# A change to a kernel

A Trainium2 kernel in Tile for eight cores. Each change is traced through the code before it is run; then its result is given, and at the end why.

## The inputs

From the reference program:

~~~python
D_MODEL = 2048
BATCH = 1
SEQ = 512
DEPTH = 2
N_META = 16
N_MIXERS = 2
EPS = 1e-6
A_INNER = 2 * D_MODEL
A_HEADS = 8
A_HEAD_IN = A_INNER // A_HEADS
A_DV = A_HEAD_IN
A_DQK = A_HEAD_IN // 2
A_CONV = 4
A_CHUNK = 64
B_HEAD_DIM = 128
B_HEADS = D_MODEL // B_HEAD_DIM
B_INNER = B_HEADS * B_HEAD_DIM
B_QBLOCK = 128
N_A = (DEPTH + 1) // 2
N_B = DEPTH // 2
kernel_name = 'hybrid_mlstm_fox_meta'
_drawn_inputs = setup_float32
def setup_float32(seed: int = 0) -> dict:
    key = jax.random.key(0)
    ks = jax.random.split(key, 24)
    nrm = jax.random.normal
    f32 = jnp.float32
    x = nrm(ks[0], (BATCH, SEQ, D_MODEL), f32)
    meta_tokens = nrm(ks[1], (N_META, D_MODEL), f32)
    a_norm = 1.0 + 0.02 * nrm(ks[2], (N_A, D_MODEL), f32)
    a_w_in = nrm(ks[3], (N_A, D_MODEL, 3 * A_INNER), f32) * D_MODEL ** -0.5
    a_conv_w = nrm(ks[4], (N_A, A_CONV, A_INNER), f32) * A_CONV ** -0.5
    a_conv_b = 0.02 * nrm(ks[5], (N_A, A_INNER), f32)
    a_w_q = nrm(ks[6], (N_A, A_HEADS, A_HEAD_IN, A_DQK), f32) * A_HEAD_IN ** -0.5
    a_w_k = nrm(ks[7], (N_A, A_HEADS, A_HEAD_IN, A_DQK), f32) * A_HEAD_IN ** -0.5
    a_w_v = nrm(ks[8], (N_A, A_HEADS, A_HEAD_IN, A_DV), f32) * A_HEAD_IN ** -0.5
    gate_in = 2 * A_HEADS * A_DQK + A_HEADS * A_DV
    a_w_gate = nrm(ks[9], (N_A, gate_in, 2 * A_HEADS), f32) * gate_in ** -0.5
    b_in = 0.1 * nrm(ks[10], (N_A, A_HEADS), f32)
    b_fg = jnp.linspace(3.0, 6.0, A_HEADS, dtype=f32)[None, :] + 0.1 * nrm(ks[11], (N_A, A_HEADS), f32)
    a_b_gate = jnp.concatenate([b_in, b_fg], axis=-1)
    a_head_norm = 1.0 + 0.02 * nrm(ks[12], (N_A, A_INNER), f32)
    a_skip = 1.0 + 0.02 * nrm(ks[13], (N_A, A_INNER), f32)
    a_w_out = nrm(ks[14], (N_A, A_INNER, D_MODEL), f32) * A_INNER ** -0.5
    b_norm = 1.0 + 0.02 * nrm(ks[15], (N_B, D_MODEL), f32)
    b_w_in = nrm(ks[16], (N_B, D_MODEL, 4 * B_INNER + B_HEADS), f32) * D_MODEL ** -0.5
    b_b_f = 3.0 + 0.5 * nrm(ks[17], (N_B, B_HEADS), f32)
    b_q_norm = 1.0 + 0.02 * nrm(ks[18], (N_B, B_HEAD_DIM), f32)
    b_k_norm = 1.0 + 0.02 * nrm(ks[19], (N_B, B_HEAD_DIM), f32)
    b_w_out = nrm(ks[20], (N_B, B_INNER, D_MODEL), f32) * B_INNER ** -0.5
    final_norm = 1.0 + 0.02 * nrm(ks[21], (D_MODEL,), f32)
    return {'x': x, 'meta_tokens': meta_tokens,
            'a_norm': a_norm, 'a_w_in': a_w_in, 'a_conv_w': a_conv_w, 'a_conv_b': a_conv_b,
            'a_w_q': a_w_q, 'a_w_k': a_w_k, 'a_w_v': a_w_v, 'a_w_gate': a_w_gate, 'a_b_gate': a_b_gate,
            'a_head_norm': a_head_norm, 'a_skip': a_skip, 'a_w_out': a_w_out,
            'b_norm': b_norm, 'b_w_in': b_w_in, 'b_b_f': b_b_f, 'b_q_norm': b_q_norm,
            'b_k_norm': b_k_norm, 'b_w_out': b_w_out, 'final_norm': final_norm}
def setup_float32(seed=0):
    import zlib
    import numpy as np
    out = dict(_drawn_inputs(seed))
    spreads = {}
    factors = {'a_conv_b': 3.274,
     'a_head_norm': 5.773,
     'a_skip': 8.0,
     'b_norm': 8.0,
     'b_q_norm': 8.0,
     'b_k_norm': 8.0,
     'final_norm': 2.764}
    for name, (base, spread) in spreads.items():
        noise = np.random.default_rng([zlib.crc32(name.encode()), seed]).standard_normal(out[name].shape)
        drawn = base * np.exp(spread * noise) if base else spread * noise
        out[name] = __import__('jax').numpy.asarray(drawn.astype(out[name].dtype))
    for name, factor in factors.items():
        out[name] = (out[name] * factor).astype(out[name].dtype)
    return out
def setup_inputs():
    return {k: jnp.asarray(v).astype(jnp.bfloat16) for k, v in setup_float32(0).items()}
~~~

## The kernel

This version passes the check below. Parts that the changes do not touch are left out, as marked.

~~~python
import math
from concourse import bass, mybir
F32 = mybir.dt.float32
BF = mybir.dt.bfloat16
FH = mybir.dt.float16
ACT = mybir.ActivationFunctionType
ALU = mybir.AluOpType
GROUPS = [list(range(8))]
CORES = ("core_a", "core_b", "hbm")
N_META = 16
EPS = 1e-6
BIG = 1e30
T0 = [0, 272]
NT = [272, 256]
SG = [[(0, 128), (128, 128), (256, 16)], [(0, 128), (128, 128)]]
# ... lines 16 to 32 left out
def kernel(tc, ins, outs):
# ... lines 34 to 46 left out
    ):
        V, S, G, PE, SP = nc.vector, nc.scalar, nc.gpsimd, nc.tensor, nc.sync
        def t272():
            return tp.tile([128, 272], F32, name="s272", bufs=4)
        def t2():
            return tp.tile([128, 2, 272], F32, name="t2", bufs=3)
        def mm_bank():
            return pmm.tile([128, 512], F32, name="mm")
        def sm_bank():
            return ptr.tile([128, 512], F32, name="tr")
# ... lines 57 to 59 left out
        SP.dma_start(out=xs[:, 1, :], in_=x[0, 112:240, cs])
        SP.dma_start(out=xs[16:128, 0, :], in_=x[0, 0:112, cs])
        cs_s = bass.ds(S.partition_id() * 256, 256)
        S.dma_start(out=xs[0:16, 0, :], in_=meta[:, cs_s])
        S.dma_start(out=xs[0:16, 2, :], in_=x[0, 240:256, cs_s])
        SP.dma_start(out=xs[:, 3:5, :], in_=x[0, 256:512, cs].rearrange("(g p) f -> p g f", p=128))
# ... lines 66 to 68 left out
        id_b = cp.tile([128, 128], BF, name="id_b")
# ... lines 70 to 72 left out
        cw = [smallf[:, 16 + 4 * j:20 + 4 * j] for j in range(4)]
        cb = smallf[:, 32:36]
        hn = smallf[:, 36:40]
# ... lines 76 to 96 left out
        def use_small2():
            V.tensor_copy(smallf[:, 36:50], small[:, 36:50])
            V.scalar_tensor_tensor(qkw[:], smallf[:, 46:47], float(128 ** -0.5), smallf[:, 47:48], op0=ALU.mult, op1=ALU.mult)
        def wtile(name, k, f, tag=None):
            return wp.tile([128, k, f], BF, name=name, tag=tag or name)
# ... lines 102 to 114 left out
        mask_ts = cp.tile([128, 128], F32, name="mask_ts")
# ... lines 116 to 131 left out
        wA = [wtile(f"wA{i}", 16, 512, tag=f"T{i}") for i in range(3)]
# ... lines 133 to 151 left out
        fng = wp.tile([128, 256], BF, name="fng")
        wBt = [None, None]
        def load_wB(which):
            wBt[which] = wtile(f"wB{which}", 16, 512, tag=("T0", "T3")[which])
            for i, off in enumerate(((0, 2048), (4096, 6160))[which]):
                SP.dma_start(out=wBt[which][:, :, 256 * i:256 * i + 256], in_=wbi[:, bass.ds(pid * 256 + off, 256)].rearrange("(k p) f -> p k f", p=128))
        def wBs(w, k, a0, n):
            return wBt[w // 2][:, k, 256 * (w % 2) + a0:256 * (w % 2) + a0 + n]
        def load_rest():
# ... lines 161 to 167 left out
            SP.dma_start(out=gwr[:, 2:4, :], in_=wg[bass.ds(pid * 256 + 2048, 256), :].rearrange("(k p) f -> p k f", p=128))
            SP.dma_start(out=gwr[:, 4:8, :], in_=wg[bass.ds(pid * 512 + 4096, 512), :].rearrange("(k p) f -> p k f", p=128))
            SP.dma_start(
                out=bgb[:],
                in_=ins["a_b_gate"][0, :].rearrange("(a s) -> s a", a=2)[bass.ds(pid, 1), :].rearrange("s a -> (s a)").partition_broadcast(128),
                allow_slow_non_contiguous=True,
            )
            for c in range(2):
                SP.dma_start(out=wo[:, 16 * c:16 * c + 16, :], in_=ins["a_w_out"][0, 2048 * c:2048 * c + 2048, :].rearrange("(k p) f -> p k f", p=128))
            SP.dma_start(out=wfr[:], in_=wbi[bass.ds(pid * 256, 256), 6144:6160].rearrange("(k p) f -> p k f", p=128))
            SP.dma_start(out=fng[:], in_=ins["final_norm"][:].partition_broadcast(128))
            load_wB(1)
        bg = cp.tile([128, 2], F32, name="bg")
        gw = wp.tile([128, 8, 16], FH, name="gw")
        gwv = wp.tile([128, 4, 16], BF, name="gwv")
        def prep_gate():
            V.tensor_copy(
                gw[:, 0:4, :].rearrange("p k (s a) -> p k s a", a=2),
                gwr[:, 0:4, :].rearrange("p k (a s) -> p k s a", a=2),
            )
            V.tensor_copy(
                gwv[:].rearrange("p k (s a) -> p k s a", a=2),
                gwr[:, 4:8, :].rearrange("p k (a s) -> p k s a", a=2),
# ... lines 191 to 203 stand in the diff
                    PE.matmul(ps[:, et * 16:et * 16 + 16], wvT[:, dt, et * 128:et * 128 + 128], gwv[:, dt, :], start=dt == 0, stop=dt == 3)
            V.tensor_copy(gw[:, 4:8, :].rearrange("p k f -> p (k f)"), ps[:, 0:64])
        def rsqrt_ip(dst, src, scale=1.0, bias=None):
            S.activation(dst, src, ACT.Ln, bias=bias if bias is not None else 0.0, scale=scale)
            S.activation(dst, dst, ACT.Exp, scale=-0.5)
        def sigmoid_from(dst, tmp, src_f32):
            S.activation(tmp, src_f32, ACT.Exp, scale=-1.0)
            S.activation(tmp, tmp, ACT.Ln, bias=onec[:])
            S.activation(dst, tmp, ACT.Exp, scale=-1.0)
        def logsig(dst, src, bias_ap, n):
            t = t272()
            S.activation(t[:, 0:n], src, ACT.Abs, bias=bias_ap)
            S.activation(t[:, 0:n], t[:, 0:n], ACT.Exp, scale=-1.0)
            S.activation(t[:, 0:n], t[:, 0:n], ACT.Ln, bias=onec[:])
            V.tensor_scalar(dst, src, bias_ap, 0.0, op0=ALU.add, op1=ALU.min)
            V.tensor_tensor(dst, dst, t[:, 0:n], op=ALU.subtract)
        def diag_cols(dst, src, n):
            for i in range(n):
                scr = tp.tile([128, 128], F32, name="dg", bufs=3)
                V.tensor_tensor_reduce(out=scr[:], in0=src[:, 128 * i:128 * i + 128], in1=id_f[:], scale=1.0, scalar=0.0,
                                       op0=ALU.mult, op1=ALU.add, accum_out=dst[:, i:i + 1])
        xT = [None, None]
        xm, qT, kT, vA, acol, xc = [None] * 2, [None] * 2, [None] * 2, [None] * 2, [None] * 2, [None] * 2
        Bc, Mc, em, yg, so, sz = [None] * 2, [None] * 2, [None] * 2, [None] * 2, [None] * 2, [None] * 2
# ... lines 228 to 232 left out
        def a_xT(h):
            N = NT[h]
            if h == 0:
                V.memset(stx[:], 1.0)
                for g in range(5):
                    r = xt_rows[g]
                    scr = tp.tile([128, 256], BF, name="b272", bufs=5)
# ... lines 240 to 243 left out
                ps = ptr.tile([128, 1024], BF, name="tr")
# ... lines 245 to 252 left out
            xT[h] = ap.tile([128, 16, N], FH, name="xT", tag=f"xT{h}")
            outs_ = [xT[h][:], stxg[:]] if h == 0 else [xT[h][:]]
            with tc.collective(replica_groups=GROUPS, shared_outs=outs_, sems=len(outs_)) as cc:
                if h == 0:
                    inc1 = cc.remote_dma_broadcast_einops(stxg[:], stx[:], remote_sem=cc.sems[1], repeat="R p f -> S p R f")
                inc = cc.remote_dma_broadcast_einops(xT[h][:], xo[:, :, 0:N], remote_sem=cc.sems[0], repeat="R p t f -> S p (R t) f")
                cc.wait_inc(cc.sems[0], inc, acquire=[xT[h][:]])
                if h == 0:
                    cc.wait_inc(cc.sems[1], inc1, acquire=[stxg[:]])
        def a_rstd():
# ... lines 263 to 265 left out
            for h in range(2):
                ps = sm_bank()
                o = 0
                for g in tg[h]:
                    r = xt_rows[g]
                    dg = tp.tile([128, 128], F32, name="dg", bufs=3)
                    V.tensor_scalar(dg[0:r, 0:r], id_f[0:r, 0:r], ssq[0:r, g:g + 1], None, op0=ALU.mult)
                    PE.matmul(ps[:, o:o + r], ones_f[0:r, 0:128], dg[0:r, 0:r], start=True, stop=True)
                    o += r
                S.copy(rs_bc[:, T0[h]:T0[h] + NT[h]], ps[:, 0:NT[h]])
        def rs(h):
            return rs_bc[:, T0[h]:T0[h] + NT[h]]
        def a_xm_init(h):
            N, P = NT[h], NP[h]
            xm[h] = ap.tile([128, 4, 3 + 384], FH, name=f"xm{h}")
            if h == 0:
                V.memset(xm[h][:, :, 0:3], 0.0)
                V.memset(xm[h][:, :, 3 + N:3 + P], 0.0)
            xc[h] = ap.tile([128, 4, 272], FH, name=f"xc{h}")
            kT[h] = ap.tile([128, 2, 384], FH, name=f"kT{h}")
            qT[h] = ap.tile([128, 2, 272], FH, name=f"qT{h}")
            if P > N:
                V.memset(kT[h][:, :, N:P], 0.0)
            vA[h] = ap.tile([128, len(SG[h]), 512], FH, name=f"vA{h}")
# ... lines 290 to 301 stand in the diff
            V.tensor_copy(xm[1][:, :, 0:3], xm[0][:, :, 272:275])
        def a_xm_f(h, f):
            N = NT[h]
            ps = mm_bank()
# ... lines 306 to 340 stand in the diff
                for d in range(2):
                    ps = mm_bank()
                    for e in range(4):
                        PE.matmul(ps[:, 0:N], w_[:, e, d * 128:d * 128 + 128], xc[h][:, e, 0:N], start=e == 0, stop=e == 3)
                    S.copy(dst[:, d, 0:N], ps[:, 0:N])
        gr = [None] * 2
        def a_gates_send(h):
            N = NT[h]
            ps = sm_bank()
            srcs = [(4 + e, xm[h][:, e, 3:3 + N]) for e in range(4)]
            srcs += [(0, qT[h][:, 0, 0:N]), (1, qT[h][:, 1, 0:N]), (2, kT[h][:, 0, 0:N]), (3, kT[h][:, 1, 0:N])]
            for i, (c, r) in enumerate(srcs):
                PE.matmul(ps[0:16, 0:N], gw[:, c, :], r, start=i == 0, stop=i == 7)
            gs = ap.tile([16, 272], F32, name="gs", tag="den")
            V.tensor_copy(gs[:, 0:N], ps[0:16, 0:N])
            gr[h] = ap.tile([16, 272], F32, name=f"gr{h}")
            with tc.collective(replica_groups=GROUPS, shared_outs=[gr[h][:, 0:N]], sems=1) as cc:
                inc = cc.remote_dma_broadcast_einops(gr[h][:, 0:N], gs[:, 0:N], remote_sem=cc.sems[0], rearrange="R (S a) f -> S (R a) f")
                cc.wait_inc(cc.sems[0], inc, acquire=[gr[h][:, 0:N]])
        def a_v1(h, i):
            ps = mm_bank()
            for e in range(4):
                PE.matmul(ps[:, :], xm[h][:, e, 3 + 128 * i:3 + 128 * i + 128], wv[:, e, :], start=e == 0, stop=e == 3)
            S.copy(vA[h][:, i, :], ps[:, :])
        def a_gates_recv(h):
            N, P = NT[h], NP[h]
            ig = ap.tile([128, 384], F32, name="ig")
            lf = t272()
            psf, psi = sm_bank(), sm_bank()
            PE.matmul(psf[:, 0:N], sel2[:, 1, :], gr[h][:, 0:N], start=True, stop=True)
            PE.matmul(psi[:, 0:N], sel2[:, 0, :], gr[h][:, 0:N], start=True, stop=True)
            logsig(lf[:, 0:N], psf[:, 0:N], bg[:, 1:2], N)
            Bc[h] = ap.tile([128, 272], F32, name=f"Bc{h}")
            Mc[h] = ap.tile([128, 272], F32, name=f"Mc{h}")
            V.tensor_tensor_scan(Bc[h][:, 0:N], ones_f[:, 0:N], lf[:, 0:N], 0.0 if h == 0 else Bc[0][:, 271:272], op0=ALU.mult, op1=ALU.add)
            if P > N:
                V.memset(ig[:, N:P], 0.0)
            V.scalar_tensor_tensor(ig[:, 0:N], psi[:, 0:N], bg[:, 0:1], Bc[h][:, 0:N], op0=ALU.add, op1=ALU.subtract)
            V.tensor_tensor_scan(Mc[h][:, 0:N], ig[:, 0:N], ig[:, 0:N], 0.0 if h == 0 else Mc[0][:, 271:272], op0=ALU.max, op1=ALU.max)
            acol[h] = ap.tile([128, 4], F32, name=f"acol{h}")
            diag_cols(acol[h], ig, len(SG[h]))
# ... lines 382 to 388 left out
        def a_scores(h, gi):
            N = NT[h]
            if gi == 0:
                wts[h] = ap.tile([128, 5, 272], FH, name="wt")
            hh, i, s0, tl, diag = mix_groups(h)[gi]
            ps = sm_bank()
            for d in range(2):
                PE.matmul(ps[:, tl:N], kT[hh][:, d, s0:s0 + 128], qT[h][:, d, tl:N], start=d == 0, stop=d == 1)
            D = t272()
            lo = tl
            if diag:
                wd = min(128, N - tl)
                mk = tp.tile([128, 128], F32, name="dg", bufs=3)
                V.tensor_tensor(mk[:, 0:wd], Mc[h][:, tl:tl + wd], mask_st[:, 0:wd], op=ALU.add)
                S.activation(D[:, tl:tl + wd], mk[:, 0:wd], ACT.Exp, bias=acol[hh][:, i:i + 1], scale=-1.0)
                lo = tl + wd
            if lo < N:
                S.activation(D[:, lo:N], Mc[h][:, lo:N], ACT.Exp, bias=acol[hh][:, i:i + 1], scale=-1.0)
            V.scalar_tensor_tensor(wts[h][:, gi, tl:N], ps[:, tl:N], 0.0625, D[:, tl:N], op0=ALU.mult, op1=ALU.mult)
        us, dens = [None] * 2, [None] * 2
        def a_num(h):
# ... lines 410 to 412 left out
            em_ = ap.tile([128, 272], F32, name="em")
# ... lines 414 to 417 left out
            us[h] = u
            sq = [tp.tile([128, 272], BF, name="b272", bufs=5) for _ in range(4)]
            for dt in range(4):
                ps = mm_bank()
                for gi, (hh, i, s0, tl, diag) in enumerate(glist):
                    PE.matmul(ps[:, tl:N], vA[hh][:, i, dt * 128:dt * 128 + 128], wt[:, gi, tl:N], start=gi == 0, stop=gi == len(glist) - 1, skip_group_check=True)
                V.tensor_tensor(u[:, dt, 0:N], ps[:, 0:N], so[h][:, dt, 0:N], op=ALU.mult)
                S.activation(sq[dt][:, 0:N], u[:, dt, 0:N], ACT.Square)
            psd = sm_bank()
            for gi, (hh, i, s0, tl, diag) in enumerate(glist):
                PE.matmul(psd[:, tl:N], ones_b[:], wt[:, gi, tl:N], start=gi == 0, stop=gi == len(glist) - 1, skip_group_check=True)
            den = ap.tile([128, 272], F32, name="den")
            S.activation(den[:, 0:N], psd[:, 0:N], ACT.Square, scale=float(EPS ** 0.5))
            V.tensor_tensor(den[:, 0:N], den[:, 0:N], em_[:, 0:N], op=ALU.max)
            dens[h] = (den, sq)
        def a_fin(h):
            N = NT[h]
            den, sq = dens[h]
            u = us[h]
            pss = sm_bank()
            for dt in range(4):
                PE.matmul(pss[:, 0:N], ones_b[:], sq[dt][:, 0:N], start=dt == 0, stop=dt == 3)
# ... lines 440 to 451 stand in the diff
                inc = cc.remote_dma_broadcast_einops(yg[h][:], y[:, :, 0:N], remote_sem=cc.sems[0], repeat="R p t f -> S p (R t) f")
                cc.wait_inc(cc.sems[0], inc, acquire=[yg[h][:]])
        hg, hTs, aux, hws, hss = [None] * 2, [None] * 2, [None] * 2, [None] * 2, [None] * 2
        def a_out(h, j):
            N = NT[h]
# ... lines 457 to 463 stand in the diff
            for g in tg[h]:
                r = xt_rows[g]
                PE.matmul(ps[:, o:o + r], xs[0:r, g, j * 128:j * 128 + 128], id_b[0:r, 0:r], start=o == 0, stop=False, skip_group_check=True)
                o += r
            for k in range(32):
                PE.matmul(ps[:, 0:N], wo[:, k, j * 128:j * 128 + 128], yg[h][:, k, :], start=False, stop=k == 31, skip_group_check=True)
            V.tensor_scalar(hw[:, j, :], ps[:, 0:N], g_b[:, j:j + 1], None, op0=ALU.mult)
            S.activation(hs[:, j, :], ps[:, 0:N], ACT.Square)
            S.copy(hT[:, j, :], ps[:, 0:N])
        def a_out_send(h):
            N = NT[h]
            hw, hs = hws[h], hss[h]
            ps = sm_bank()
            for j in range(2):
                PE.matmul(ps[0:24, 0:N], wf24[:, j].rearrange("p s a -> p (s a)"), hw[:, j, :], start=j == 0, stop=False)
            for j in range(2):
                PE.matmul(ps[0:24, 0:N], ss24[:].rearrange("p s a -> p (s a)"), hs[:, j, :], start=False, stop=j == 1)
            ax = ap.tile([24, N], F32, name="ax", tag="den")
            V.tensor_copy(ax[:], ps[0:24, 0:N])
            hg[h] = ap.tile([128, 16, N], FH, name=f"hg{h}", tag=f"xT{h}")
            aux[h] = ap.tile([24, N], F32, name=f"aux{h}", tag=f"gr{h}")
            with tc.collective(replica_groups=GROUPS, shared_outs=[hg[h][:], aux[h][:]], sems=2) as cc:
                i1 = cc.remote_dma_broadcast_einops(hg[h][:], hw[:], remote_sem=cc.sems[1], repeat="R p t f -> S p (R t) f")
                i0 = cc.remote_dma_broadcast_einops(aux[h][:], ax[:], remote_sem=cc.sems[0], rearrange="R (S a) f -> S (R a) f")
                cc.wait_inc(cc.sems[1], i1, acquire=[hg[h][:]])
                cc.wait_inc(cc.sems[0], i0, acquire=[aux[h][:]])
        kB, vB, qB, zB, r2c = [None] * 2, [None] * 2, [None] * 2, [None] * 2, [None] * 2
        msbs, r2s = [None] * 2, [None] * 2
        def b_aux(h):
# ... lines 493 to 506 left out
            qB[h] = ap.tile([128, 2, 256], FH, name=f"qB{h}", tag=f"qT{h}")
            kB[h] = ap.tile([128, 2, 272], FH, name=f"kB{h}", tag=f"kT{h}")
            vB[h] = ap.tile([128, len(SG[h]), 256], BF, name=f"vB{h}", tag=f"xm{h}")
            zB[h] = ap.tile([128, 2, 256], BF, name=f"zB{h}", tag=f"so{h}")
# ... lines 511 to 535 left out
        def b_qkn(h, which, st_):
            N = NT[h]
            q0 = N - 256
            o, n = (0, N) if which == 1 else (q0, 256)
            pss, sqs = st_
            r = t2()[:, :, 0:n]
            for a in range(2):
                ps2 = sm_bank()
                PE.matmul(ps2[:, 0:n], ones_b[:], sqs[a][:, 0:n], start=True, stop=True)
                V.scalar_tensor_tensor(r[:, a, :], ps2[:, 0:n], 1.0 / 128, msbs[h][:, o:o + n], op0=ALU.mult, op1=ALU.add)
            rsqrt_ip(r, r)
            for a in range(2):
                if which == 1:
                    V.scalar_tensor_tensor(kB[h][:, a, 0:n], pss[a][:, 0:n], qkw[:], r[:, a, :], op0=ALU.mult, op1=ALU.mult)
                else:
                    V.tensor_tensor(qB[h][:, a, :], pss[a][:, 0:n], r[:, a, :], op=ALU.mult)
        def b_v(h):
            for i, (s0, sn) in enumerate(SG[h]):
                ps = mm_bank()
                for k in range(16):
                    PE.matmul(ps[0:sn, 0:256], hg[h][:, k, s0:s0 + sn], wBs(2, k, 0, 256), start=k == 0, stop=k == 15)
                S.activation(vB[h][0:sn, i, :], ps[0:sn, 0:256], ACT.Copy, scale=r2c[h][0:sn, i:i + 1])
        def b_z(h):
            N = NT[h]
            q0 = N - 256
            pr = t2()[:, :, 0:256]
            for a in range(2):
                ps = mm_bank()
                for k in range(16):
                    PE.matmul(ps[:, 0:256], wBs(3, k, a * 128, 128), hg[h][:, k, q0:N], start=k == 0, stop=k == 15)
                V.tensor_tensor(pr[:, a, :], ps[:, 0:256], r2s[h][:, q0:N], op=ALU.mult)
            sg = t2()[:, :, 0:256]
# ... lines 568 to 639 stand in the diff
            ps = mm_bank()
            for j in range(2):
# ... lines 642 to 724 stand in the diff
            b_qkn(0, 1, st_)
            b_v(0)
# ... lines 727 to 769 stand in the diff
~~~

## The check

Each version is built for the chip and then run in the instruction-level simulator with its race detector on. The run must end, and the outputs must be finite and agree with the reference within bounds. A version can fail by a data race, a semaphore race, a deadlock, NaN or inf, wrong values, a read of memory that it has not written, or a refusal by the build. The simulator fills memory that was never written with NaN and refuses most reads of bytes that still belong to an earlier tile. Tile gives a tile its slot at its first write; tiles of one tag take their slots in the order in which the code first writes them, while other ready work may be reordered; a deadlock over slots is found when the kernel is built.

## Change 1, to the kernel above

~~~diff
--- before.py
+++ after.py
@@ -191,13 +191,17 @@
             )
             V.tensor_copy(bg[:], bgb[:])
             V.tensor_copy(wf24[:, :, :, 0:2], wfr[:].rearrange("p k (s a) -> p k s a", a=2))
-        def fold_gate_v():
+        wvTs = []
+        def fold_T():
             wvT = ap.tile([128, 4, 512], BF, name="wvT", tag="u")
             for dt in range(4):
                 ps = ptr.tile([128, 1024], BF, name="tr")
                 for et in range(4):
                     PE.transpose(ps[:, et * 128:et * 128 + 128], wv[:, et, dt * 128:dt * 128 + 128], id_b[:])
                 V.tensor_copy(wvT[:, dt, :], ps[:, 0:512])
+            wvTs.append(wvT)
+        def fold_mm():
+            wvT = wvTs[0]
             ps = sm_bank()
             for et in range(4):
                 for dt in range(4):
@@ -290,12 +294,10 @@
             so[h] = ap.tile([128, 4, 272], FH, name=f"so{h}")
             if h == 0:
                 sz[h] = ap.tile([128, 4, 272], FH, name=f"sz{h}", tag="sz")
-        def a_xm0_mm():
-            banks = [mm_bank() for _ in range(4)]
-            for k in range(16):
+        def a_xm0_mm(banks, k0, k1):
+            for k in range(k0, k1):
                 for f in range(4):
                     PE.matmul(banks[f][:, 0:272], wA[0][:, k, f * 128:f * 128 + 128], xT[0][:, k, 0:272], start=k == 0, stop=k == 15)
-            return banks
         def a_xm0_evac(banks):
             for f in range(4):
                 V.tensor_tensor(xm[0][:, f, 3:3 + 272], banks[f][:, 0:272], rs(0), op=ALU.mult)
@@ -306,35 +308,53 @@
             for k in range(16):
                 PE.matmul(ps[:, 0:N], wA[0][:, k, f * 128:f * 128 + 128], xT[h][:, k, 0:N], start=k == 0, stop=k == 15)
             V.tensor_tensor(xm[h][:, f, 3:3 + N], ps[:, 0:N], rs(h), op=ALU.mult)
-        def a_conv2(h, fp):
-            N = NT[h]
-            c = t2()[:, :, 0:N]
-            for i in range(2):
-                f = 2 * fp + i
-                V.tensor_scalar(c[:, i, :], xm[h][:, f, 3:3 + N], cw[3][:, f:f + 1], cb[:, f:f + 1], op0=ALU.mult, op1=ALU.add)
-                for j in (2, 1, 0):
-                    V.scalar_tensor_tensor(c[:, i, :], xm[h][:, f, j:j + N], cw[j][:, f:f + 1], c[:, i, :], op0=ALU.mult, op1=ALU.add)
-            sg = t2()[:, :, 0:N]
+        scr_tiles, scr_next = [None] * 2, [0, 0]
+        def scr2(h):
+            n = (8, 4)[h]
+            if scr_tiles[h] is None:
+                scr_tiles[h] = ap.tile([128, n, 2, 272], F32, name=f"scr{h}", tag=("yg", "xT0")[h])
+            i = scr_next[h] % n
+            scr_next[h] += 1
+            return scr_tiles[h][:, i, :, 0:NT[h]]
+        cbuf, ozbuf = {}, {}
+        def a_conv_c(h, f):
+            N = NT[h]
+            if f % 2 == 0:
+                cbuf[h, f // 2] = scr2(h)
+            c = cbuf[h, f // 2][:, f % 2, :]
+            V.tensor_scalar(c, xm[h][:, f, 3:3 + N], cw[3][:, f:f + 1], cb[:, f:f + 1], op0=ALU.mult, op1=ALU.add)
+            for j in (2, 1, 0):
+                V.scalar_tensor_tensor(c, xm[h][:, f, j:j + N], cw[j][:, f:f + 1], c, op0=ALU.mult, op1=ALU.add)
+        def a_conv_s(h, fp):
+            c = cbuf[h, fp]
+            sg = scr2(h)
+            cbuf[h, fp] = (c, sg)
             sigmoid_from(sg, sg, c)
-            V.tensor_tensor(xc[h][:, 2 * fp:2 * fp + 2, 0:N], sg, c, op=ALU.mult)
-        def a_oz2(h, which, fp):
-            N = NT[h]
-            pr = t2()[:, :, 0:N]
-            for i in range(2):
-                f = 2 * fp + i
-                ps = mm_bank()
-                for k in range(16):
-                    PE.matmul(ps[:, 0:N], wA[which][:, k, f * 128:f * 128 + 128], xT[h][:, k, 0:N], start=k == 0, stop=k == 15)
-                V.tensor_tensor(pr[:, i, :], ps[:, 0:N], rs(h), op=ALU.mult)
-            if h == 1 and which == 2 and fp == 0:
+        def a_conv_x(h, fp):
+            c, sg = cbuf[h, fp]
+            V.tensor_tensor(xc[h][:, 2 * fp:2 * fp + 2, 0:NT[h]], sg, c, op=ALU.mult)
+        def a_oz(h, which, f):
+            N = NT[h]
+            if f % 2 == 0:
+                ozbuf[h, which, f // 2] = scr2(h)
+            ps = mm_bank()
+            for k in range(16):
+                PE.matmul(ps[:, 0:N], wA[which][:, k, f * 128:f * 128 + 128], xT[h][:, k, 0:N], start=k == 0, stop=k == 15)
+            V.tensor_tensor(ozbuf[h, which, f // 2][:, f % 2, :], ps[:, 0:N], rs(h), op=ALU.mult)
+        def a_oz_s(h, which, fp):
+            N = NT[h]
+            pr = ozbuf[h, which, fp]
+            if which == 1:
+                sigmoid_from(so[h][:, 2 * fp:2 * fp + 2, 0:N], pr, pr)
+            else:
+                sg = scr2(h)
+                ozbuf[h, which, fp] = (pr, sg)
+                sigmoid_from(sg, sg, pr)
+        def a_oz_x(h, fp):
+            if h == 1 and fp == 0:
                 sz[1] = ap.tile([128, 4, 272], FH, name="sz1", tag="sz")
-            d = (so if which == 1 else sz)[h][:, 2 * fp:2 * fp + 2, 0:N]
-            if which == 1:
-                sigmoid_from(d, pr, pr)
-            else:
-                sg = t2()[:, :, 0:N]
-                sigmoid_from(sg, sg, pr)
-                V.tensor_tensor(d, sg, pr, op=ALU.mult)
+            pr, sg = ozbuf[h, 2, fp]
+            V.tensor_tensor(sz[h][:, 2 * fp:2 * fp + 2, 0:NT[h]], sg, pr, op=ALU.mult)
         def a_qk(h):
             N = NT[h]
             for w_, dst in ((wq, qT[h]), (wk, kT[h])):
@@ -440,12 +460,21 @@
             r = ap.tile([128, 272], F32, name="rn", tag="em")
             V.scalar_tensor_tensor(r[:, 0:N], pss[:, 0:N], 1.0 / 512, den[:, 0:N], op0=ALU.mult, op1=ALU.add)
             rsqrt_ip(r[:, 0:N], r[:, 0:N])
+            dens[h] = r
+        def a_fin_b(h):
+            N = NT[h]
+            r, u = dens[h], us[h]
             y = ap.tile([128, 4, 272], FH, name="y", tag="yA")
+            sxs = []
             for dt in range(4):
                 sx = tp.tile([128, 272], FH, name="b272", bufs=5)
                 V.tensor_scalar(sx[:, 0:N], xc[h][:, dt, 0:N], sk[:, dt:dt + 1], None, op0=ALU.mult)
+                sxs.append(sx)
+            for dt in range(4):
                 V.tensor_tensor(u[:, dt, 0:N], u[:, dt, 0:N], r[:, 0:N], op=ALU.mult)
-                V.scalar_tensor_tensor(u[:, dt, 0:N], u[:, dt, 0:N], hn[:, dt:dt + 1], sx[:, 0:N], op0=ALU.mult, op1=ALU.add)
+            for dt in range(4):
+                V.scalar_tensor_tensor(u[:, dt, 0:N], u[:, dt, 0:N], hn[:, dt:dt + 1], sxs[dt][:, 0:N], op0=ALU.mult, op1=ALU.add)
+            for dt in range(4):
                 V.tensor_tensor(y[:, dt, 0:N], u[:, dt, 0:N], sz[h][:, dt, 0:N], op=ALU.mult)
             yg[h] = ap.tile([128, 32, N], FH, name="yg", tag="yg")
             with tc.collective(replica_groups=GROUPS, shared_outs=[yg[h][:]], sems=1) as cc:
@@ -457,7 +486,7 @@
             if j == 0:
                 hTs[h] = ap.tile([128, 2, N], BF, name=f"hT{h}")
                 hws[h] = ap.tile([128, 2, N], FH, name="hw")
-                hss[h] = ap.tile([128, 2, N], BF, name="hs")
+                hss[h] = ap.tile([128, 2, N], BF, name="hs", tag="em")
             hT, hw, hs = hTs[h], hws[h], hss[h]
             ps = mm_bank()
             o = 0
@@ -568,72 +597,81 @@
             sigmoid_from(sg, sg, pr)
             V.tensor_tensor(zB[h][:, :, :], sg, pr, op=ALU.mult)
         yT, yq, yqh, Pms = {}, {}, {}, {}
-        def b_attn_s(b, a):
+        def b_scores(b):
             h, qi = b // 2, b % 2
             tb = N_META + 128 * b
             ns = tb + 128
-            lhs = qB[h][:, a, 128 * qi:128 * qi + 128]
-            ps = psc.tile([128, 512], F32, name="sc")
             two = ns > 512
-            pd = mm_bank()[:, 0:128] if two else ps[:, tb:ns]
-            mx = tp.tile([128, 8], F32, name="mx", bufs=4)
-            cd = tp.tile([128, 128], F32, name="dg", bufs=3)
-            V.tensor_tensor(cd[:], cfull[a][:, tb:ns], mask_ts[:], op=ALU.add)
-            segs = []
-            for lo, hi, dst, d0 in ((0, tb, ps, 0), (tb, ns, pd, tb)):
-                for hh in range(2):
-                    c0, c1 = max(lo, T0[hh]), min(hi, T0[hh] + NT[hh])
-                    if c0 < c1:
-                        segs.append((hh, c0, c1, dst, d0))
-            for hh, c0, c1, dst, d0 in segs:
-                PE.matmul(dst[:, c0 - d0:c1 - d0], lhs, kB[hh][:, a, c0 - T0[hh]:c1 - T0[hh]], start=True, stop=True, skip_group_check=True)
-            V.tensor_tensor_reduce(out=ps[:, 0:tb], in0=ps[:, 0:tb], in1=cfull[a][:, 0:tb], scale=1.0, scalar=-3e38,
-                                   op0=ALU.subtract, op1=ALU.max, accum_out=mx[:, 4:5])
-            V.tensor_tensor_reduce(out=pd, in0=pd, in1=cd[:], scale=1.0, scalar=mx[:, 4:5],
-                                   op0=ALU.subtract, op1=ALU.max, accum_out=mx[:, 0:1])
-            V.tensor_scalar(mx[:, 1:2], mx[:, 0:1], -1.0, None, op0=ALU.mult)
-            Pm = tp.tile([128, 528], BF, name="Pm", bufs=3)
-            if two:
-                S.activation(Pm[:, 0:tb], ps[:, 0:tb], ACT.Exp, bias=mx[:, 1:2], accum_out=mx[:, 5:6])
-                S.activation(Pm[:, tb:ns], pd, ACT.Exp, bias=mx[:, 1:2], accum_out=mx[:, 6:7])
-                V.tensor_tensor(mx[:, 2:3], mx[:, 5:6], mx[:, 6:7], op=ALU.add)
-            else:
-                S.activation(Pm[:, 0:ns], ps[:, 0:ns], ACT.Exp, bias=mx[:, 1:2], accum_out=mx[:, 2:3])
-            V.reciprocal(mx[:, 3:4], mx[:, 2:3])
-            V.tensor_scalar(Pm[:, 0:ns], Pm[:, 0:ns], mx[:, 3:4], None, op0=ALU.mult)
-            Pms[b, a] = Pm
-        def b_attn_v(b, a):
+            st_ = []
+            for a in range(2):
+                lhs = qB[h][:, a, 128 * qi:128 * qi + 128]
+                ps = psc.tile([128, 512], F32, name="sc")
+                pd = mm_bank()[:, 0:128] if two else ps[:, tb:ns]
+                mx = tp.tile([128, 8], F32, name="mx", bufs=4)
+                cd = tp.tile([128, 128], F32, name="dg", bufs=3)
+                V.tensor_tensor(cd[:], cfull[a][:, tb:ns], mask_ts[:], op=ALU.add)
+                for lo, hi, dst, d0 in ((0, tb, ps, 0), (tb, ns, pd, tb)):
+                    for hh in range(2):
+                        c0, c1 = max(lo, T0[hh]), min(hi, T0[hh] + NT[hh])
+                        if c0 < c1:
+                            PE.matmul(dst[:, c0 - d0:c1 - d0], lhs, kB[hh][:, a, c0 - T0[hh]:c1 - T0[hh]], start=True, stop=True, skip_group_check=True)
+                st_.append((ps, pd, mx, cd))
+            return st_
+        def b_soft(b, st_):
+            tb = N_META + 128 * b
+            ns = tb + 128
+            two = ns > 512
+            for a, (ps, pd, mx, cd) in enumerate(st_):
+                V.tensor_tensor_reduce(out=ps[:, 0:tb], in0=ps[:, 0:tb], in1=cfull[a][:, 0:tb], scale=1.0, scalar=-3e38,
+                                       op0=ALU.subtract, op1=ALU.max, accum_out=mx[:, 4:5])
+                V.tensor_tensor_reduce(out=pd, in0=pd, in1=cd[:], scale=1.0, scalar=mx[:, 4:5],
+                                       op0=ALU.subtract, op1=ALU.max, accum_out=mx[:, 0:1])
+                V.tensor_scalar(mx[:, 1:2], mx[:, 0:1], -1.0, None, op0=ALU.mult)
+                Pm = tp.tile([128, 528], BF, name="Pm", bufs=4)
+                if two:
+                    S.activation(Pm[:, 0:tb], ps[:, 0:tb], ACT.Exp, bias=mx[:, 1:2], accum_out=mx[:, 5:6])
+                    S.activation(Pm[:, tb:ns], pd, ACT.Exp, bias=mx[:, 1:2], accum_out=mx[:, 6:7])
+                else:
+                    S.activation(Pm[:, 0:ns], ps[:, 0:ns], ACT.Exp, bias=mx[:, 1:2], accum_out=mx[:, 2:3])
+                Pms[b, a] = Pm
+            for a, (ps, pd, mx, cd) in enumerate(st_):
+                if two:
+                    V.tensor_tensor(mx[:, 2:3], mx[:, 5:6], mx[:, 6:7], op=ALU.add)
+                V.reciprocal(mx[:, 3:4], mx[:, 2:3])
+                V.tensor_scalar(Pms[b, a][:, 0:ns], Pms[b, a][:, 0:ns], mx[:, 3:4], None, op0=ALU.mult)
+        def b_attn_v(b):
             h, qi = b // 2, b % 2
             ns = N_META + 128 * b + 128
-            Pm = Pms[b, a]
             grp = []
             for hh in range(h + 1):
                 for i, (s0, sn) in enumerate(SG[hh]):
                     g0 = T0[hh] + s0
                     if g0 < ns:
                         grp.append((hh, i, g0, min(sn, ns - g0)))
-            pt = ptr.tile([128, 1024], BF, name="tr")
-            pT = tp.tile([128, 5, 128], BF, name="pT")
-            for gi, (hh, i, g0, sn) in enumerate(grp):
-                PE.transpose(pt[0:sn, gi * 128:gi * 128 + 128], Pm[:, g0:g0 + sn], id_b[:])
-            for gi, (hh, i, g0, sn) in enumerate(grp):
-                (V.tensor_copy if gi % 2 == 0 else S.copy)(pT[0:sn, gi, :], pt[0:sn, gi * 128:gi * 128 + 128])
+            pTs = []
+            for a in range(2):
+                Pm = Pms[b, a]
+                pt = ptr.tile([128, 1024], BF, name="tr")
+                pT = tp.tile([128, 5, 128], BF, name="pT")
+                for gi, (hh, i, g0, sn) in enumerate(grp):
+                    PE.transpose(pt[0:sn, gi * 128:gi * 128 + 128], Pm[:, g0:g0 + sn], id_b[:])
+                for gi, (hh, i, g0, sn) in enumerate(grp):
+                    (V.tensor_copy if gi % 2 == 0 else S.copy)(pT[0:sn, gi, :], pt[0:sn, gi * 128:gi * 128 + 128])
+                pTs.append(pT)
+            yT[b] = ap.tile([128, 2, 128], FH, name=f"yT{b}")
             po = mm_bank()
-            for gi, (hh, i, g0, sn) in enumerate(grp):
-                PE.matmul(po[:, 0:128], vB[hh][0:sn, i, a * 128:a * 128 + 128], pT[0:sn, gi, :], start=gi == 0, stop=gi == len(grp) - 1)
-            if a == 0:
-                yT[b] = ap.tile([128, 2, 128], FH, name=f"yT{b}")
-            S.copy(yT[b][:, a, :], po[:, 0:128])
-        def b_send(b):
-            h, qi = b // 2, b % 2
-            V.tensor_tensor(yT[b][:], yT[b][:], zB[h][:, :, 128 * qi:128 * qi + 128], op=ALU.mult)
+            for a in range(2):
+                for gi, (hh, i, g0, sn) in enumerate(grp):
+                    PE.matmul(po[:, 128 * a:128 * a + 128], vB[hh][0:sn, i, a * 128:a * 128 + 128], pTs[a][0:sn, gi, :],
+                              start=gi == 0, stop=gi == len(grp) - 1, skip_group_check=True)
+            V.tensor_tensor(yT[b][:], po[:, 0:256].rearrange("p (a t) -> p a t", a=2), zB[h][:, :, 128 * qi:128 * qi + 128], op=ALU.mult)
+        def b_yq(b):
             if b % 2 == 0:
                 yqh[b // 2] = ap.tile([128, 2, 16, 128], FH, name=f"yq{b}", tag=f"xT{b // 2}")
             yq[b] = yqh[b // 2][:, b % 2]
-            with tc.collective(replica_groups=GROUPS, shared_outs=[yq[b]], sems=1) as cc:
-                inc = cc.remote_dma_broadcast_einops(yq[b], yT[b][:], remote_sem=cc.sems[0], repeat="R p t f -> S p (R t) f")
-                cc.wait_inc(cc.sems[0], inc, acquire=[yq[b]])
-        fps, stgs, ogs = {}, {}, []
+        def b_send(cc, sem, b):
+            return cc.remote_dma_broadcast_einops(yq[b], yT[b][:], remote_sem=sem, repeat="R p t f -> S p (R t) f")
+        sts, fos = {}, {}
         def b_out(b):
             h, qi = b // 2, b % 2
             q0 = NT[h] - 256 + 128 * qi
@@ -642,83 +680,121 @@
                 PE.matmul(ps[:, 128 * j:128 * j + 128], hTs[h][:, j, q0:q0 + 128], id_b[:], start=j == 0, stop=False, skip_group_check=True)
             for k in range(16):
                 PE.matmul(ps[:, 0:256], yq[b][:, k, :], wbo[:, k, :], start=False, stop=k == 15, skip_group_check=True)
-            st = tp.tile([128, 1], F32, name="st")
+            st = ap.tile([128, 1], F32, name=f"st{b}")
             scr = tp.tile([128, 256], BF, name="b272", bufs=5)
             S.activation(scr[:], ps[:, 0:256], ACT.Square, accum_out=st[:])
-            o_raw = ap.tile([128, 256], F32, name="o_raw", tag=f"Bc{b % 2}")
-            V.tensor_tensor(o_raw[:], ps[:, 0:256], fng[:], op=ALU.mult)
-            stg = ap.tile([128, 8, 1], F32, name=f"stg{b}")
-            with tc.collective(replica_groups=GROUPS, shared_outs=[stg[:]], sems=1) as cc:
-                inc = cc.remote_dma_broadcast_einops(stg[:], st[:], remote_sem=cc.sems[0], repeat="R p f -> S p R f")
-                cc.wait_inc(cc.sems[0], inc, acquire=[stg[:]])
-            fps[b], stgs[b] = o_raw, stg
+            fo = ap.tile([128, 256], FH, name=f"fo{b}", tag=f"yT{b}")
+            V.tensor_tensor(fo[:], ps[:, 0:256], fng[:], op=ALU.mult)
+            sts[b], fos[b] = st, fo
+        ogs, stgs = {}, {}
+        def b_og(b):
+            ogs[b] = og01[:, b] if b < 2 else og23[:, b - 2]
+            stgs[b] = ap.tile([128, 8, 1], F32, name=f"stg{b}")
+        def b_send_out(cc, sems, b):
+            i0 = cc.remote_dma_broadcast_einops(stgs[b][:], sts[b][:], remote_sem=sems[0], repeat="R p f -> S p R f")
+            i1 = cc.remote_dma_broadcast_einops(ogs[b], fos[b][:], remote_sem=sems[1], repeat="R p f -> S p R f")
+            return i0, i1
         def b_fin(b):
             rst = tp.tile([128, 1], F32, name="rst")
             V.tensor_reduce(rst[:], stgs[b][:].rearrange("p r q -> p q r"), axis=mybir.AxisListType.X, op=ALU.add)
             rsqrt_ip(rst[:], rst[:], scale=1.0 / 2048, bias=epsc[:])
-            fo = ap.tile([128, 256], BF, name=f"fo{b}", tag=f"yT{b}")
-            V.tensor_scalar(fo[:], fps[b][:], rst[:], None, op0=ALU.mult)
-            if b == 0:
-                ogs.append(ap.tile([128, 4, 8, 256], BF, name="og", tag="yg"))
-            og = ogs[0][:, b]
-            with tc.collective(replica_groups=GROUPS, shared_outs=[og], sems=1) as cc:
-                inc = cc.remote_dma_broadcast_einops(og, fo[:], remote_sem=cc.sems[0], repeat="R p f -> S p R f")
-                cc.wait_inc(cc.sems[0], inc, acquire=[og])
-            SP.dma_start(
-                out=out[0, 128 * b:128 * b + 128, :].rearrange("t (r c) -> t r c", r=8),
-                in_=og,
-            )
+            ob = obs[:, b]
+            V.tensor_scalar(ob[:, 0:5, :], ogs[b][:, 0:5, :], rst[:], None, op0=ALU.mult)
+            S.activation(ob[:, 5:8, :], ogs[b][:, 5:8, :], ACT.Copy, scale=rst[:])
+            SP.dma_start(out=out[0, 128 * b:128 * b + 128, 0:1280].rearrange("t (r c) -> t r c", r=5), in_=ob[:, 0:5, :])
+            S.dma_start(out=out[0, 128 * b:128 * b + 128, 1280:2048].rearrange("t (r c) -> t r c", r=3), in_=ob[:, 5:8, :])
         with tc.manual_schedule(engines={mybir.EngineType.PE, mybir.EngineType.DVE, mybir.EngineType.Activation, mybir.EngineType.Pool, mybir.EngineType.SP}):
             a_xT(0)
             load_rest()
             a_xT(1)
             a_xm_init(0)
             a_xm_init(1)
-            banks = a_xm0_mm()
+            banks = [mm_bank() for _ in range(4)]
+            a_xm0_mm(banks, 0, 8)
             a_rstd()
+            a_xm0_mm(banks, 8, 16)
             use_small()
             a_xm0_evac(banks)
-            a_conv2(0, 0)
-            a_oz2(0, 1, 0)
-            a_conv2(0, 1)
-            a_oz2(0, 1, 1)
-            a_oz2(0, 2, 0)
+            a_conv_c(0, 0)
+            a_conv_c(0, 1)
+            a_conv_s(0, 0)
+            a_oz(0, 1, 0)
+            a_oz(0, 1, 1)
+            a_oz_s(0, 1, 0)
+            a_conv_c(0, 2)
+            a_conv_c(0, 3)
+            a_conv_s(0, 1)
+            a_conv_x(0, 0)
+            a_oz(0, 1, 2)
+            a_oz(0, 1, 3)
+            a_conv_x(0, 1)
+            a_oz_s(0, 1, 1)
+            a_oz(0, 2, 0)
+            prep_gate()
+            fold_T()
+            a_oz(0, 2, 1)
+            fold_mm()
             a_qk(0)
-            prep_gate()
-            fold_gate_v()
-            a_oz2(0, 2, 1)
             a_gates_send(0)
-            for f in range(4):
-                a_xm_f(1, f)
+            a_oz_s(0, 2, 0)
+            a_oz(0, 2, 2)
+            a_oz_x(0, 0)
+            a_oz(0, 2, 3)
+            use_small2()
+            a_gates_recv(0)
+            a_oz_s(0, 2, 1)
             for i in range(3):
                 a_v1(0, i)
-            use_small2()
-            a_gates_recv(0)
-            load_wB(0)
-            a_oz2(1, 1, 0)
+            a_oz_x(0, 1)
+            a_xm_f(1, 0)
             for gi in range(3):
                 a_scores(0, gi)
-            a_oz2(1, 1, 1)
+            a_xm_f(1, 1)
+            a_xm_f(1, 2)
             a_num(0)
-            a_conv2(1, 0)
+            a_xm_f(1, 3)
+            load_wB(0)
             a_fin(0)
-            a_conv2(1, 1)
-            a_oz2(1, 2, 0)
+            a_fin_b(0)
+            a_oz(1, 1, 0)
+            a_conv_c(1, 0)
+            a_oz(1, 1, 1)
+            a_conv_c(1, 1)
+            a_conv_s(1, 0)
+            a_oz_s(1, 1, 0)
+            a_oz(1, 1, 2)
+            a_conv_c(1, 2)
+            a_conv_x(1, 0)
+            a_oz(1, 1, 3)
+            a_conv_c(1, 3)
+            a_conv_s(1, 1)
+            a_oz_s(1, 1, 1)
+            for i in range(2):
+                a_v1(1, i)
+            a_conv_x(1, 1)
             a_qk(1)
             a_gates_send(1)
-            for i in range(2):
-                a_v1(1, i)
             a_out(0, 0)
             a_gates_recv(1)
             a_out(0, 1)
             a_out_send(0)
             cfull = [wp.tile([128, 528], F32, name=f"cfull{a}", tag=("wq", "wk")[a]) for a in range(2)]
-            for gi in range(5):
+            a_oz(1, 2, 0)
+            for gi in range(3):
                 a_scores(1, gi)
-            a_oz2(1, 2, 1)
+            a_oz(1, 2, 1)
+            for gi in range(3, 5):
+                a_scores(1, gi)
+            a_oz_s(1, 2, 0)
+            a_oz(1, 2, 2)
             a_num(1)
+            a_oz_x(1, 0)
+            a_oz(1, 2, 3)
+            a_fin(1)
+            a_oz_s(1, 2, 1)
+            a_oz_x(1, 1)
+            a_fin_b(1)
             b_aux(0)
-            a_fin(1)
             st_ = b_qk(0, 1)
             b_c(0)
             st2 = b_qk(0, 0)
@@ -727,43 +803,67 @@
             b_qkn(0, 0, st2)
             wbo = wtile("wbo", 16, 256, tag="T1")
             SP.dma_start(out=wbo[:], in_=ins["b_w_out"][0].rearrange("(k p) f -> p k f", p=128))
-            for a in range(2):
-                b_attn_s(0, a)
+            st_ = b_scores(0)
             a_out(1, 0)
-            for a in range(2):
-                b_attn_v(0, a)
-            for a in range(2):
-                b_attn_s(1, a)
+            b_soft(0, st_)
+            st_ = b_scores(1)
             a_out(1, 1)
             a_out_send(1)
+            b_soft(1, st_)
             b_z(0)
-            for a in range(2):
-                b_attn_v(1, a)
-            b_send(0)
-            b_send(1)
+            b_attn_v(0)
+            b_attn_v(1)
+            b_yq(0)
+            b_yq(1)
+            with tc.collective(replica_groups=GROUPS, shared_outs=[yqh[0][:]], sems=2) as cc:
+                i0 = b_send(cc, cc.sems[0], 0)
+                i1 = b_send(cc, cc.sems[1], 1)
+                cc.wait_inc(cc.sems[0], i0, acquire=[yq[0]])
+                cc.wait_inc(cc.sems[1], i1, acquire=[yq[1]])
             b_aux(1)
             st_ = b_qk(1, 1)
             b_c(1)
             st2 = b_qk(1, 0)
             b_qkn(1, 1, st_)
+            b_z(1)
+            b_qkn(1, 0, st2)
+            st_ = b_scores(2)
             b_v(1)
-            b_qkn(1, 0, st2)
-            for a in range(2):
-                b_attn_s(2, a)
-            b_z(1)
-            for a in range(2):
-                b_attn_v(2, a)
-            b_send(2)
-            for a in range(2):
-                b_attn_s(3, a)
-            for a in range(2):
-                b_attn_v(3, a)
-            b_send(3)
-            for b in range(2):
-                b_out(b)
-            for b in range(2):
-                b_fin(b)
-            b_out(2)
-            b_out(3)
-            b_fin(2)
+            b_soft(2, st_)
+            og01 = ap.tile([128, 2, 8, 256], FH, name="og01", tag="yg")
+            b_og(0)
+            b_og(1)
+            b_out(0)
+            b_out(1)
+            with tc.collective(replica_groups=GROUPS, shared_outs=[og01[:], stgs[0][:], stgs[1][:]], sems=4) as cc:
+                for b in range(2):
+                    i0, i1 = b_send_out(cc, cc.sems[2 * b:2 * b + 2], b)
+                    cc.wait_inc(cc.sems[2 * b], i0, acquire=[stgs[b][:]])
+                    cc.wait_inc(cc.sems[2 * b + 1], i1, acquire=[ogs[b]])
+            b_attn_v(2)
+            st_ = b_scores(3)
+            b_soft(3, st_)
+            b_yq(2)
+            b_yq(3)
+            obs = wp.tile([128, 4, 8, 256], BF, name="obs", tag="T4")
+            og23 = wp.tile([128, 2, 8, 256], FH, name="og23", tag="T2")
+            b_og(2)
+            b_og(3)
+            with tc.collective(replica_groups=GROUPS, shared_outs=[yqh[1][:], ogs[2], stgs[2][:], ogs[3], stgs[3][:]], sems=6) as cc:
+                inc = b_send(cc, cc.sems[0], 2)
+                cc.wait_inc(cc.sems[0], inc, acquire=[yq[2]])
+                b_out(2)
+                b_attn_v(3)
+                inc = b_send(cc, cc.sems[1], 3)
+                cc.wait_inc(cc.sems[1], inc, acquire=[yq[3]])
+                i0, i1 = b_send_out(cc, cc.sems[2:4], 2)
+                cc.wait_inc(cc.sems[2], i0, acquire=[stgs[2][:]])
+                cc.wait_inc(cc.sems[3], i1, acquire=[ogs[2]])
+                for b in range(2):
+                    b_fin(b)
+                b_out(3)
+                b_fin(2)
+                i0, i1 = b_send_out(cc, cc.sems[4:6], 3)
+                cc.wait_inc(cc.sems[4], i0, acquire=[stgs[3][:]])
+                cc.wait_inc(cc.sems[5], i1, acquire=[ogs[3]])
             b_fin(3)
~~~

### Trace

1. Hunks in order.
- `fold_gate_v` becomes `fold_T` and `fold_mm`: wvT (tag "u"), "tr" banks.
- `a_xm0_mm(banks, k0, k1)`: four mm banks, k split in two.
- `a_conv2`/`a_oz2` become smaller functions using `scr2(h)`: scr0 [128,8,2,272] F32 on tag "yg", scr1 [128,4,2,272] F32 on tag "xT0".
- `a_fin` is split into `a_fin` and `a_fin_b`; four sx tiles (tag b272) are live together.
- `hs` moves to tag "em".
- Attention: `b_scores`, `b_soft`, `b_attn_v` (two pT, one po bank), `b_yq`, `b_send`.
- Output: fo in FH on tag yT{b}, st{b} in ap, og01 on "yg", og23 on "T2", obs on "T4"; merged collectives.
- Main schedule reordered.

2. fold_T/fold_mm. wvT is written by `V.tensor_copy(wvT[:, dt, :], ps[:, 0:512])` and read in fold_mm; only a_oz(0,2,1) is between. prep_gate writes gwv before fold_mm, and fold_mm writes gw[:, 4:8] before `a_gates_send(0)` reads it. u of a_num(0) takes tag "u" later. This closes.

3. a_xm0_mm: k=0 has start, k=15 has stop, on banks held across a_rstd. a_rstd uses `sm_bank()`, a different pool. The four groups sit in four tiles, and no second start touches their banks. No fault here.

4. Ring of scr0, modulo 8, h=0. Calls: conv_c(0,0) slot 0, conv_s(0,0) 1, oz(0,1,0) 2, conv_c(0,2) 3, conv_s(0,1) 4, oz(0,1,2) 5, oz(0,2,0) 6, oz_s(0,2,0) 7, oz(0,2,2) 0, oz_s(0,2,1) 1. Slots 0 and 1 were last read by `a_conv_x(0, 0)`, traced much earlier. Bytes: 8·2·272·4 = 17408, and yg is 32·272·2 = 17408. Last access to scr0 is a_oz_x(0,1), before a_fin_b(0) makes yg[0]. The ring and the lifetime both hold.

5. Ring of scr1, modulo 4, h=1. oz(1,1,0) 0, conv_c(1,0) 1, conv_s(1,0) 2, oz(1,1,2) 3, conv_c(1,2) 0 (after a_oz_s(1,1,0) read it), conv_s(1,1) 1 (after a_conv_x(1,0)), then oz(1,2,0) 2, oz_s(1,2,0) 3, oz(1,2,2) 0 (after a_conv_x(1,1)), oz_s(1,2,1) 1. Within the ring nothing is overwritten early. Size 4·2·272·4 = 8704 equals xT0's 16·272·2 = 8704. xT[0] is last read in a_oz(0,2,3), so scr1's start is sound.

6. When does scr1 end? The last four ring calls stand after `a_out_send(0)` in the schedule, and a_oz_x(1,1) reads scr1 last. Inside a_out_send(0): `hg[h] = ap.tile([128, 16, N], FH, name=f"hg{h}", tag=f"xT{h}")`, so hg[0] is the next tile on tag xT0. It is first written by that collective's broadcast. With one slot for the tag, hg[0] has to wait until a_oz_x(1,1) has run.

7. Is that only a delay? The broadcast is not issued by PE, DVE or ACT, so those queues may run ahead: a_oz(1,2,0) on PE needs wA[2], xT[1] and an mm bank. The first reader of hg[0] is in the b_ phase after a_fin_b(1). So the reuse alone need not close a cycle. Something between a_out_send(0) and a_oz_x(1,1) must need that collective's completion.

8. Candidates are tiles that the collective reads: hw and ax. hw(0) is next replaced in a_out(1,0), after a_oz_x(1,1), so it is harmless. ax is `ap.tile([24, N], F32, name="ax", tag="den")`. Its neighbours on tag "den" in code order: gs(0), den(0), gs(1), ax(0), den(1), ax(1). den(1) is made in a_num(1), which stands before a_oz_s(1,2,1) and a_oz_x(1,1).

9. Following the chain: `S.activation(den[:, 0:N], psd[:, 0:N], ACT.Square, ...)` in a_num(1) is the first write of den(1). It needs ax(0) released. ax(0) is read by `i0 = cc.remote_dma_broadcast_einops(aux[h][:], ax[:], ...)`, which follows `i1` (the hg send) in the same collective whose shared_outs name hg[0]. That send cannot go until hg[0] has the slot, hence until scr1's last accessor. Those accessors include the `sigmoid_from` activations of a_oz_s(1,2,1), behind den(1) on the ACT queue. The schedule is manual for ACT, DVE, PE, Pool and SP, so the order written is the order kept; the Trainium skill states ScalarE's queue to be strict FIFO. The chain is a cycle: den(1) → ax(0) sent → hg[0] slot → scr1 released → a_oz_s(1,2,1) on ACT → den(1).

10. Did the old order have it? There a_oz2 took its scratch from tp's t2; tag xT0 held only xT[0] ahead of hg[0]. xT[0] was done by a_oz2(0,2,1), so ax(0) went out without waiting on ACT work after a_num(1). The cycle is new.

11. It rests on ap giving one slot to each of these tags; the pool lines are left out. The indications: tags are numbered per half (xm0/xm1, gr0/gr1), and unlike most of tp's tiles no ap tile names a bufs. Doubling would add large amounts: yg and the two xT tags alone hold 34816 bytes, beside three 16 KiB wA tiles, a fourth wB tag and the 16 KiB-per-half wo, against roughly 208 KiB usable per partition by the Trainium skill. One slot is very likely. Two slots on "den" would break the cycle.

12. Remaining places. hs on "em": order em(0), rn(0), hs(0), em(1). hs(0) is read by PE in a_out_send(0), which does not wait on the collective, so em(1) can proceed. sx uses four of five b272 buffers, and the sq tiles were read in a_fin; that fits.

13. po: both heads share one bank, the a=0 group finishing before a=1 starts in other columns. The second start clears bits, not data, so the first result stays. The V multiply reads PSUM and SBUF, one PSUM input. Legal. Two pT live at once need two tp slots; tp's default is unseen. Pm has bufs=4 for four live tiles.

14. Output: fo2 on yT2 is written after send 2 and waits for its read; b_fin(0), b_fin(1) and b_fin(2) read stgs and ogs acquired earlier. og23 takes T2 after a_oz(1,2,3). obs on T4 follows a tile whose lines are left out. Nothing decides here.

15. Weighing: the slot cycle of step 9 is met on every schedule that keeps the written engine order, and would be found when the kernel is built, ahead of any numeric effect. The doubt is the unseen bufs of ap. Forecast: a deadlock over slots between tags xT0 and den.

Verdict before the run: it deadlocks (chance of passing: 13 in 100).

### Result

The version deadlocked.

~~~text
concourse.bass_interp.DeadlockException: Deadlock detected!
Tile hg0_1143 (needed by I-1145, InstRemoteDMABroadcastHostgenTriggerAnt from kernel.py::514) is waiting for a slot of tag 'xT0' of pool 'act' (bufs=1); all of that tag's slots are held by scr1_878.
Tile den_1293 (needed by I-1294, InstActivation from kernel.py::450) is waiting for a slot of tag 'den' (without tag= or offset=, a tile's tag is its name) of pool 'act' (bufs=1); all of that tag's slots are held by ax_1141.
If the tiles on a line above must be live at the same time, raise bufs= for their tag or give some of them another tag.
Core 0, ins I-1146, InstRegisterAlu from kernel.py::514 deadlocked waiting for instruction I-1145, InstRemoteDMABroadcastHostgenTriggerAnt from kernel.py::514 to start in instruction I-1146
Core 0, ins I-1147, InstRemoteDMABroadcastHostgenTriggerAnt from kernel.py::515 deadlocked waiting for instruction I-1145, InstRemoteDMABroadcastHostgenTriggerAnt from kernel.py::514 to complete in instruction I-1147
Core 0, ins I-1147, InstRemoteDMABroadcastHostgenTriggerAnt from kernel.py::515 deadlocked waiting for instruction I-1146, InstRegisterAlu from kernel.py::514 to start in instruction I-1147
Core 0, ins I-1148, InstRemoteDMABroadcastHostgenTriggerAnt from kernel.py::516 deadlocked waiting for instruction I-1145, InstRemoteDMABroadcastHostgenTriggerAnt from kernel.py::514 to complete in instruction I-1148
Core 0, ins I-1148, InstRemoteDMABroadcastHostgenTriggerAnt from kernel.py::516 deadlocked waiting for instruction I-1147, InstRemoteDMABroadcastHostgenTriggerAnt from kernel.py::515 to start in instruction I-1148
Core 0, ins I-1149, InstRemoteWaitInc from kernel.py::517 deadlocked waiting for instruction I-1147, InstRemoteDMABroadcastHostgenTriggerAnt from kernel.py::515 to complete in instruction I-1149
[cut]
~~~

## Trying a fix

Steps 6 to 9 already found this cycle: hg0_1143 waits for scr1_878 on tag xT0, den_1293 for ax_1141 on tag den, both bufs=1. A repair can free one tag; Bc{h}, with 1088 bytes and its last printed use done, can hold ax without new space.

~~~diff
--- before.py
+++ after.py
@@ -508,5 +508,5 @@
             for j in range(2):
                 PE.matmul(ps[0:24, 0:N], ss24[:].rearrange("p s a -> p (s a)"), hs[:, j, :], start=False, stop=j == 1)
-            ax = ap.tile([24, N], F32, name="ax", tag="den")
+            ax = ap.tile([24, N], F32, name="ax", tag=f"Bc{h}")
             V.tensor_copy(ax[:], ps[0:24, 0:N])
             hg[h] = ap.tile([128, 16, N], FH, name=f"hg{h}", tag=f"xT{h}")
~~~

den(1) then follows gs(1), whose send needs no scratch of half 1, so ACT reaches a_oz_s(1,2,1), scr1 is released and hg[0] gets its slot. Bc[0] is likely read last in a_num(0) and Bc[1] in a_num(1), each before its ax. Tag Bc{h} already has 1088 bytes. The remaining risk is a fault the deadlock hid: two live pT tiles on tp's unseen default, the score banks, or a race in the merged collectives. Passing is more likely than not. Chance of passing: 77 in 100.

The patched version passed the check.

The run confirms that moving `ax` off "den" is enough, and no second fault showed; the patched version was not run on a chip. The patch cures the fault and keeps the whole change; hg[0] still waits for `a_oz_x(1, 1)`. "whose send needs no scratch of half 1" is false: gs(1) derives from xc[1], computed through scr1, but does not wait for scr1's release. "Bc[0] is likely read last in a_num(0)" is false: the first scan of `a_gates_recv(1)` reads `Bc[0][:, 271:272]` later, though still before `a_out_send(0)` writes ax(0). That no left-out line reads Bc[0] after that point, and where Bc[1] is read last, cannot be seen in the printed code.

## Why change 1 failed

A tile's first write waits while all of its tag's slots are held, as the message shows; ScalarE's FIFO queue is stated by the Trainium skill. The release of a slot must not depend on work queued behind an instruction that itself waits, directly or through other slots, for whatever needs that slot. Before change 1 the `ax`/den reuse was harmless, because a_oz2's scratch came from `t2()` and hg0 had only xT[0] ahead of it on its tag.

On a chip. The build stops while the instructions are being ordered, so no program exists and nothing reaches a chip.

The trace in hindsight. The forecast was right, and step 9 decided it; steps 6 to 8 supply its parts. In step 6, "that collective's broadcast" has to be read as I-1145, which comes from the `with` line and is the first to need hg0's slot; the hg send of step 9 is I-1147 and waits for it.

Step 11 is false twice. "yg and the two xT tags alone hold 34816 bytes": xT1 has N = 256, so 16·256·2 = 8192, and the sum is 17408 + 8704 + 8192 = 34304. "16 KiB-per-half wo": `a_out` reads columns j·128 for j = 0 and 1, and `wbo`, filled from the whole of `b_w_out[0]`, is 256 wide; at that width a half is 16·256·2 = 8192 bytes.

Step 11's one-slot conclusion rested on left-out pool lines; the message settles it with `bufs=1`. Step 2's u, step 13's pT count and step 14's T4 also rest on left-out lines; the patched version passed with all three unchanged.

To carry over. When scratch is moved onto a single-slot tag, find the tag's next tile and check that the scratch's last reader is written before it. If not, check whether that reader, or anything it queues behind, waits for the next tile's first write or for work that follows that write. Here the wait ran through a slot held by a source of the same collective.
